# A change to a kernel

A Trainium2 kernel in raw Bass for eight cores. Each change is traced through the code before it is run; then its result is given, and at the end why.

## The inputs

From the reference program:

~~~python
D_MODEL = 1024
BATCH = 8
SEQ = 2048
DEPTH = 2
DEC_BATCH = 128
DEC_SEQ = 8
PAST_LEN = 16384
N_META = 16
D_CONV = D_MODEL
CONV_W = 31
D_POOL = D_MODEL
POOL_WINDOWS = (2, 4, 8, 16)
N_POOL_GROUPS = len(POOL_WINDOWS)
POOL_GC = D_POOL // N_POOL_GROUPS
POOL_MAX = max(POOL_WINDOWS)
D_FF = ((8 * D_MODEL // 3 + 127) // 128) * 128
FFN_CONV_W = 3
D_IN = 2 * D_CONV + D_POOL + 2 * D_MODEL
EPS = 1e-6
def setup_inputs(seed: int = 0) -> dict:
    key = jax.random.key(seed)
    ks = jax.random.split(key, 24)
    f32 = jnp.float32
    nrm = lambda k, shape, s: (jax.random.normal(k, shape, f32) * s)
    return {
        "x_prompt": nrm(ks[0], (BATCH, SEQ, D_MODEL), 1.0),
        "x_sample": nrm(ks[1], (DEC_BATCH, DEC_SEQ, D_MODEL), 1.0),
        "state_conv": nrm(ks[2], (DEPTH, DEC_BATCH, CONV_W - 1, D_CONV), 0.5),
        "state_pool": nrm(ks[3], (DEPTH, DEC_BATCH, POOL_MAX - 1, D_POOL), 1.0),
        "state_ffn": nrm(ks[4], (DEPTH, DEC_BATCH, FFN_CONV_W - 1, 2 * D_FF), 1.0),
        "meta_tokens": nrm(ks[5], (N_META, D_MODEL), 1.0),
        "norm1_g": 1.0 + nrm(ks[6], (DEPTH, D_MODEL), 0.02),
        "w_in": nrm(ks[7], (DEPTH, D_MODEL, D_IN), D_MODEL ** -0.5),
        "conv_dw": nrm(ks[8], (DEPTH, CONV_W, D_CONV), CONV_W ** -0.5),
        "conv_b": nrm(ks[9], (DEPTH, D_CONV), 0.02),
        "ln_g": 1.0 + nrm(ks[10], (DEPTH, D_CONV), 0.02),
        "ln_b": nrm(ks[11], (DEPTH, D_CONV), 0.02),
        "w_conv_out": nrm(ks[12], (DEPTH, D_CONV, D_MODEL), D_CONV ** -0.5),
        "w_pool": nrm(ks[13], (DEPTH, N_POOL_GROUPS, POOL_GC, POOL_GC), POOL_GC ** -0.5),
        "pool_scale": 1.0 + nrm(ks[14], (DEPTH, D_POOL), 0.02),
        "w_out": nrm(ks[15], (DEPTH, D_MODEL, D_MODEL), D_MODEL ** -0.5),
        "norm2_g": 1.0 + nrm(ks[16], (DEPTH, D_MODEL), 0.02),
        "w_up": nrm(ks[17], (DEPTH, D_MODEL, 2 * D_FF), D_MODEL ** -0.5),
        "ffn_dw": nrm(ks[18], (DEPTH, FFN_CONV_W, 2 * D_FF), FFN_CONV_W ** -0.5),
        "w_down": nrm(ks[19], (DEPTH, D_FF, D_MODEL), D_FF ** -0.5),
        "final_g": 1.0 + nrm(ks[20], (D_MODEL,), 0.02),
    }
~~~

## The kernel

This version passes the check below. Parts that the changes do not touch are left out, as marked.

~~~python
import numpy as np
from contextlib import ExitStack
import concourse.bass as bass
import concourse.mybir as mybir
from concourse.bass_utils import run_bass_kernel_spmd
F32 = mybir.dt.float32
BF16 = mybir.dt.bfloat16
AF = mybir.ActivationFunctionType
ALU = mybir.AluOpType
D = 1024
NCH = 8
SEQ = 2048
NMETA = 16
NSEQ = 16
DSEQ = 8
NS = NSEQ * DSEQ
NTOK = NMETA + SEQ + NS
DEPTH = 2
DFF = 2816
NF = 22
CW = 31
CJ = 8
PWIN = (2, 4, 8, 16)
EPS = 1e-6
NSLOT = 6
NRING = 6
TW = 510
MAXT = 1172
V_N1G, V_CB, V_LNG, V_LNB, V_PS, V_N2G, V_FG = 0, 2, 4, 6, 8, 10, 12
NVEC = 13
class Seg:
    def __init__(self, kind, lo, n, pc):
        self.kind, self.lo, self.n, self.pc = kind, lo, n, pc
class Tile:
    def __init__(self, idx, lo, n, segs):
        self.idx, self.lo, self.n, self.segs = idx, lo, n, segs
class Group:
    def __init__(self, idx, p0, pw, has_s):
        self.idx, self.p0, self.pw, self.has_s = idx, p0, pw, has_s
        self.first, self.last = idx == 0, has_s
        self.tg = pw + (NS if has_s else 0)
        self.tiles = [Tile(i, TW * i, TW, [Seg("P", TW * i, TW, 0)]) for i in range(pw // TW)]
        lo = TW * (pw // TW)
        segs = [Seg("P", lo, pw - lo, 0)] if lo < pw else []
        if has_s:
            segs.append(Seg("S", 0, NS, pw - lo))
        if segs:
            self.tiles.append(Tile(len(self.tiles), lo, pw - lo + (NS if has_s else 0), segs))
        self.nt = len(self.tiles)
        self.end = self.nt - 1
GROUPS = [Group(0, 0, 1020, False), Group(1, 1020, 1044, True)]
NPW = 3
NWIN = NPW + NSEQ
class Sig:
    def __init__(self, handle, name, old, step=1):
        self.sem, self.name, self.step = handle, name, step
        self.at = old.at if old else {}
        self.known, self.count = bool(old), 0
    def hit(self, key):
        self.count += self.step
        self.at[key] = self.count
        return self.sem
class Engine:
    def __init__(self, eng):
        self.e, self.seen = eng, {}
    def wait_ge(self, sig, key):
        v = sig.at[key] if sig.known else sig.at.get(key, 0)
        if v > self.seen.get(sig.name, 0):
            self.e.wait_ge(sig.sem, v)
            self.seen[sig.name] = v
SIGS = ("const zsq za zg cv zp wp gb wco ga wo ls uv ug dn "
        "sq sd sga cs zx sgb sgc lsq lm2 lln lsd av ag gl "
        "rs hn fha fsa sha glu fhz fsz shz lvar lna lu lu2 cso et ps pb pm gat xo mask dcv vt1 vt gt1 gt hw hh am xd yf gam").split()
class P:
    def __init__(self, old=None):
        self.nc = nc = bass.Bass("TRN2", target_bir_lowering=False)
        self.es = es = ExitStack()
        self.old = old
        di = lambda name, shape: nc.dram_tensor(name, shape, F32, kind="ExternalInput").ap()
        do = lambda name, shape: nc.dram_tensor(name, shape, F32, kind="ExternalOutput").ap()
        a = self.ap = {}
        a["tokens"] = di("tokens", [128, NCH * NTOK])
        a["old_conv"] = di("old_conv", [DEPTH, NSEQ, 22, D])
        a["old_pool"] = di("old_pool", [DEPTH, NSEQ, 7, D])
        a["state_conv"] = di("state_conv", [DEPTH, 128, NCH * NSEQ * 30])
        a["state_pool"] = di("state_pool", [DEPTH, 128, NCH * NSEQ * 15])
        a["state_ffn"] = di("state_ffn", [DEPTH, 128, 2 * NF * 2 * NSEQ])
        a["vectors"] = di("vectors", [128, NCH * NVEC])
# ... lines 89 to 105 left out
        sb = lambda name, shape, dt=BF16: es.enter_context(nc.sbuf_tensor(name, shape, dt))
        self.bank = [es.enter_context(nc.psum_tensor(f"bank{i}", [128, 512], F32)) for i in range(8)]
# ... lines 108 to 114 left out
        self.mask = sb("mask", [128, 32])
# ... lines 116 to 122 left out
        self.hw = sb("hw", [128, NCH, 10 * NWIN])
        self.hh = [sb(f"hh{l}", [128, NCH, 2]) for l in range(DEPTH)]
        self.sq = [sb(f"sq{i}", [128, 512]) for i in range(3)]
        self.f = [sb(f"f{i}", [128, 512], F32) for i in range(2)]
        self.wsum = [sb(f"wsum{i}", [128, 528], F32) for i in range(2)]
        self.lu = [self.f[1]] + self.wsum
        self.awid = awid = 30 + 1044 + NSEQ * 38
        with ExitStack() as one:
            self.cs = one.enter_context(nc.sbuf_tensor("cs", [128, NCH, MAXT], BF16))
            self.pm = one.enter_context(nc.sbuf_tensor("pm", [128, NCH, MAXT], BF16))
            self.sconv = one.enter_context(nc.sbuf_tensor("sconv", [128, NCH, NSEQ * 30], BF16))
            self.spool = one.enter_context(nc.sbuf_tensor("spool", [128, NCH, NSEQ * 15], BF16))
        self.act = sb("act", [128, NF, MAXT])
        with ExitStack() as two:
            sbt = lambda name, shape, dt=BF16: two.enter_context(nc.sbuf_tensor(name, shape, dt))
            self.acc = [sbt(f"acc{i}", [128, 512], F32) for i in range(4)]
            self.gl = [sbt(f"gl{i}", [128, 512], F32) for i in range(3)]
            self.accg = [sbt(f"accg{i}", [128, 512], F32) for i in range(4)]
        with ExitStack() as ahead:
            self.xa = ahead.enter_context(nc.sbuf_tensor("xahead", [128, NCH, TW], F32))
        with ExitStack() as zero:
            self.ident = zero.enter_context(nc.sbuf_tensor("ident", [128, 128], F32))
        self.zext = [sb(f"zext{i}", [128, 15 + 1044 + NSEQ * 23]) for i in range(2)]
        self.shift = [sb("shift0", [128, 4, awid])]
        self.sg = [sb(f"sg{i}", [128, 512], F32) for i in range(3)]
        with ExitStack() as five:
            self.shift.append(five.enter_context(nc.sbuf_tensor("shift1", [128, 4, awid], BF16)))
        self.lnA = sb("lnA", [128, MAXT], F32)
        self.lnB = sb("lnB", [128, MAXT], F32)
        self.lnrest = sb("lnrest", [128, 4 * awid - 4 * MAXT])
        with ExitStack() as six:
            self.tailF = [six.enter_context(nc.sbuf_tensor(f"tailF{i}", [128, 2 * NF, n], F32)) for i, n in enumerate((2, 2 * NSEQ))]
        self.tailA = [sb(f"tailA{i}", [128, NCH, n], F32) for i, n in enumerate((30, NS))]
        self.tailP = [[sb(f"tailP{i}{j}", [128, n], F32) for j in range(2)] for i, n in enumerate((15, NS))]
        self.et = sb("et", [128, 16], F32)
        self.aful = [sb(f"aext{i}", [128, 3 + awid]) for i in range(2)]
        self.dcv = [sb(f"dcv{i}", [128, CJ * 4, 32]) for i in range(2)]
        self.aext = [b[:, 3:] for b in self.aful]
        was = old.s if old else {}
        self.s = {n: Sig(es.enter_context(nc.semaphore(f"s_{n}")), n, was.get(n)) for n in SIGS}
        dma = lambda n: Sig(es.enter_context(nc.semaphore(n)), n, was.get(n), 16)
        for n in [f"wload{i}" for i in range(NSLOT)] + [f"xpart{t}{k}" for t in range(2) for k in range(4)] + ["pin", "rin0", "rin1", "rina", "xin0", "xin1", "xin2", "yout0", "yout1", "yout2", "yold0", "yold1", "xnew0", "xnew1", "cin0", "cin1", "fin0", "fin1", "pout0", "pout1", "xain", "stin", "sfin", "mout", "fout", "scopy"]:
            self.s[n] = dma(n)
        self.wload = [self.s[f"wload{i}"] for i in range(NSLOT)]
        self.rin = [self.s["rin0"], self.s["rin1"]]
# ... lines 168 to 172 left out
        self.fin = [self.s["fin0"], self.s["fin1"]]
# ... lines 174 to 182 left out
    for G in GROUPS:
# ... lines 184 to 206 left out
def xcols(G, t):
    lo = NCH * (G.p0 + t.lo)
    return slice(lo, lo + NCH * t.n)
def sview(t, G, H):
    w = H + DSEQ
    return t[:, H + G.pw:H + G.pw + NSEQ * w].rearrange("p (s w) -> p s w", w=w)
def ext(t, G, H, seg, back):
    if seg.kind == "P":
        lo = H + seg.lo - back
        return t[:, lo:lo + seg.n]
    return sview(t, G, H)[:, :, H - back:H - back + DSEQ]
def cols(b, seg):
    v = b[:, seg.pc:seg.pc + seg.n]
    return v if seg.kind == "P" else v.rearrange("p (s t) -> p s t", t=DSEQ)
def tails(G, t, H):
    out = []
    for seg in t.segs if G.last else []:
        if seg.kind == "P":
            lo = max(seg.lo, G.pw - H)
            if seg.lo + seg.n > lo:
                out.append((0, seg.pc + lo - seg.lo, seg.lo + seg.n - lo, lo - (G.pw - H)))
        else:
            out.append((1, seg.pc, seg.n, 0))
    return out
def wins(b, w, lo, hi):
    return b.rearrange("p (n k) -> p n k", k=w)[:, :, lo:hi]
def up_cols(b, t, back):
    return b[:, 2 - back:2 - back + t.n] if len(t.segs) == 1 else wins(b[:, 0:10 * NWIN], 10, 2 - back, 10 - back)
def tile_cols(b, t):
    return b[:, 0:t.n] if len(t.segs) == 1 else wins(b[:, 0:t.n], 8, 0, 8)
def mix_units(G):
    return [(2 * q + cc, t) for q in (3, 2, 1, 0) for t in G.tiles for cc in range(2)]
def merge_units(G):
    n = 6 if G.nt == 2 else 4
    return [(d, t) for t in G.tiles for d in range(n)] + [(d, t) for d in range(n, NCH) for t in G.tiles]
def by_tile(G):
    return [(d, t) for t in G.tiles for d in range(NCH)]
def up_units(G):
    return [(f, t) for t in G.tiles for f in (0, 1)] + [(f, t) for f in range(2, NF) for t in G.tiles]
def down_units(G, l):
    n = 4 if G.last and l + 1 == DEPTH else 6
    return [(d, t) for d in range(n) for t in G.tiles] + [(d, t) for t in G.tiles for d in range(n, NCH)]
LN_PLAN = {2: ((0, 8, 5, 6, 1), (7, 2, 12, 14, 1)),
           3: ((0, 8, 5, 6, 1), (7, 1, 16, 17, 1), (18, 2, 23, 25, 2))}
def ab_hook(G, t):
    return LN_PLAN[G.nt][t.idx][2]
def square_hook(G, t, c):
    return LN_PLAN[G.nt][t.idx][0] + c // LN_PLAN[G.nt][t.idx][1]
def applied(G, h):
    done = 0
    for t in G.tiles:
        first, rate = LN_PLAN[G.nt][t.idx][3:]
        n = rate * max(0, h - first + 1)
        if G.nt == 2 and h >= NCH * G.nt:
            n += h - NCH * G.nt + 1
        done += min(NCH, n)
    return done
def ahead_unit(t):
    return (4, 9, 12)[t.idx]
def store_chunk(k):
    return 2 + k
def load_unit(t, k):
    return 1 + 3 * (4 * t.idx + k)
def sq_slot(K, key):
    return K.bk.get(("sq", key), 0)
def pe_program(K):
    nc, pe, S, bk = K.nc, K.pe, K.s, K.bk
    freed = {}
    ring = [0]
    def take(name, b=None):
        if b is None:
            b = ring[0] % NRING
            ring[0] += 1
        bk[name] = b
        if b in freed:
            pe.wait_ge(*freed[b])
        return b
    def norm_sum(kind, G, l, c, t):
        i = (kind, G.idx, l, t.idx, c)
        if kind == "n1" and l == 0 and G.idx > 0:
            b = bk[("ahead", t.idx)] = take(i) if c == 0 else bk[("ahead", t.idx)]
        else:
            b = 6 + t.idx % 2
            if c == 0 and b in freed:
                pe.wait_ge(*freed[b])
        pe.wait_ge(S["sq"], i)
        nc.tensor.matmul(K.bank[b][:, 0:t.n], lhsT=K.onesD[:, :], rhs=K.sq[sq_slot(K, i)][:, 0:t.n],
                         start=(c == 0), stop=(c == NCH - 1)).then_inc(S["zsq"].hit(i), 1)
        freed[b] = (S["sd"], (kind, G.idx, l, t.idx))
    def weight(*tag):
        i = K.wi[tag]
        pe.wait_ge(K.wload[i % NSLOT], i)
        return K.wslot[i % NSLOT]
    def dense(b, w, cc, src, t, sig, key, nkc=8):
        for kc in range(nkc):
            ins = nc.tensor.matmul(K.bank[b][:, 0:t.n], lhsT=w[:, kc, 128 * cc:128 * (cc + 1)], rhs=src[:, kc, t.lo:t.lo + t.n],
                                   start=(kc == 0), stop=(kc == nkc - 1))
        ins.then_inc(S[sig].hit(key), 1)
    pe.wait_ge(S["const"], "all")
    pend = []
    for G in GROUPS:
        g, t0 = G.idx, G.tiles[0]
        for l in range(DEPTH):
# ... lines 310 to 313 left out
            for t in G.tiles:
                four = [(take((nm, g, l, c, t.idx), 6 + (nm == "zg") if (t.idx, c) == (1, 0) else None), nm, w, c)
                        for c in (0, 1) for nm, w in (("za", wa), ("zg", wg))]
                for kc in range(8):
                    pe.wait_ge(S["hn"], ("n1", g, l, t.idx, kc))
                    for b, nm, w, c in four:
                        ins = nc.tensor.matmul(K.bank[b][:, 0:t.n], lhsT=w[:, kc, 128 * c:128 * (c + 1)], rhs=K.h[:, kc, t.lo:t.lo + t.n],
# ... lines 321 to 338 left out
                        norm_sum("n1", G, l, c, G.tiles[1])
            def conv(c):
                r, w = K.shift[c % 2], K.dcv[c % 2]
                pe.wait_ge(S["dcv"], (g, l, c))
                for t in G.tiles:
                    i = (g, l, c, t.idx)
                    b = take(("cv",) + i)
                    pe.wait_ge(K.rin[c % 2], (g, l, c))
                    if c == 0:
                        pe.wait_ge(S["rina"], (g, l))
                    for seg in t.segs:
                        for j in range(CJ):
# ... lines 351 to 355 left out
            def ln_sum(c, t):
                i = (g, l, t.idx, c)
                if c == 0:
                    pe.wait_ge(*freed[6])
                    pe.wait_ge(*freed[7])
                pe.wait_ge(S["cs"], (g, l, c, t.idx))
                nc.tensor.matmul(K.bank[6][:, 0:t.n], lhsT=K.onesD[:, :], rhs=K.cs[:, c, t.lo:t.lo + t.n],
                                 start=(c == 0), stop=(c == NCH - 1))
                pe.wait_ge(S["lsq"], i)
                nc.tensor.matmul(K.bank[7][:, 0:t.n], lhsT=K.onesD[:, :], rhs=K.sq[sq_slot(K, ("ln",) + i)][:, 0:t.n],
                                 start=(c == 0), stop=(c == NCH - 1)).then_inc(S["ls"].hit(i), 1)
                freed[6] = freed[7] = (S["lvar"], (g, l, t.idx))
            for c in range(2, NCH):
# ... lines 369 to 388 left out
            for u, (d, t) in enumerate(mix_units(G)):
# ... lines 390 to 395 left out
                for c2 in range(2):
                    pe.wait_ge(S["pb"], (g, l, d - d % 2 + c2, t.idx))
                dense(b, wp, d % 2, K.pm[:, d - d % 2:d - d % 2 + 2, :], t, "wp", i, nkc=2)
                freed[b] = (S["pm"], i)
# ... lines 400 to 409 left out
            for u, (d, t) in enumerate(merge_units(G), len(mix_units(G))):
# ... lines 411 to 415 left out
                b = take(("wco",) + i)
                pe.wait_ge(S["cso"], (g, l, t.idx, NCH - 1))
                dense(b, wc, d % 2, K.cs, t, "wco", i)
                freed[b] = (S["gam"], i)
                for t2 in G.tiles[1:]:
                    for c in range(NCH):
                        if u == square_hook(G, t2, c) + 1:
                            ln_sum(c, t2)
            for d, t in by_tile(G):
                i = (g, l, d, t.idx)
                wo = weight("wo", g, l, d // 2)
                b = take(("wo",) + i)
                pe.wait_ge(S["gat"], (g, l, NCH - 1, t.idx))
                dense(b, wo, d % 2, K.pm, t, "wo", i)
                freed[b] = (S["xo"], i)
                while len(pend) > (0 if t.idx < 2 else 3):
                    norm_sum(*pend.pop(0))
                pend.append(("n2", G, l, d, t))
            def past_rows(b, fc):
                pe.wait_ge(S["sfin"], l)
                return nc.tensor.matmul(wins(K.bank[b][:, 10 * NPW:10 * NWIN], 10, 0, 2), lhsT=K.identb[:, :],
                                        rhs=wins(K.sffn[:, fc, :], 2, 0, 2), start=False, stop=True)
            def up(b, w, cc, kc, t):
                one = len(t.segs) == 1
                rhs = K.hx[:, kc, t.lo:t.lo + 2 + t.n] if one else K.hw[:, kc, :]
                return nc.tensor.matmul(K.bank[b][:, 0:2 + t.n if one else 10 * NWIN], lhsT=w[:, kc, 128 * cc:128 * (cc + 1)], rhs=rhs,
                                        start=(kc == 0), stop=(kc == 7 and one))
            wv, wg = weight("uv", g, l, 0), weight("ug", g, l, 0)
            for t in G.tiles:
                four = [(take((nm, g, l, f, t.idx), 6 + (nm == "ug") if (t.idx, f) == (1, 1) else None), nm, w, f)
                        for f in (0, 1) for nm, w in (("uv", wv), ("ug", wg))]
                if len(t.segs) > 1:
                    pe.wait_ge(S["hw"], (g, l))
                for kc in range(8):
                    pe.wait_ge(S["hn"], ("n2", g, l, t.idx, kc))
                    for b, nm, w, f in four:
                        ins = up(b, w, f, kc, t)
# ... lines 453 to 470 left out
                    if len(t.segs) > 1:
                        ins = past_rows(b, fc)
                    ins.then_inc(S[nm].hit(i), 1)
                    freed[b] = (S[done], i)
            kind, nl = ("n1", l + 1) if l + 1 < DEPTH else ("fin", 0)
            ahead = l + 1 == DEPTH and not G.last
            for u, (d, t) in enumerate(down_units(G, l)):
                i = (g, l, d, t.idx)
                b = take(("dn",) + i)
                for kc in range(NF):
                    if kc in (0, NF - 2, NF - 1):
                        pe.wait_ge(S["am"], (g, l, max(kc, NF - 3), t.idx))
                    w = weight("dn", g, l, d // 2, kc // 8)
                    ins = nc.tensor.matmul(K.bank[b][:, 0:t.n], lhsT=w[:, kc % 8, 128 * (d % 2):128 * (d % 2 + 1)],
                                           rhs=K.act[:, kc, t.lo:t.lo + t.n], start=(kc == 0), stop=(kc == NF - 1))
                    while kc == 8 and pend and t.idx < 2:
                        norm_sum(*pend.pop(0))
                ins.then_inc(S["dn"].hit(i), 1)
                freed[b] = (S["xd"], i)
                if t.idx < 2:
                    pend.append((kind, G, nl, d, t))
                if ahead:
                    for t2 in GROUPS[g + 1].tiles:
                        if u == ahead_unit(t2):
                            for c in range(NCH):
                                norm_sum("n1", GROUPS[g + 1], 0, c, t2)
            pend += [(kind, G, nl, c, t) for t in G.tiles[2:] for c in range(NCH)]
            while pend and kind == "fin" and G.last:
                norm_sum(*pend.pop(0))
def pair(a, G, t, k):
    lo = NCH * (G.p0 + t.lo) + 2 * k * t.n
    return a[:, lo:lo + 2 * t.n].rearrange("p (c n) -> p c n", n=t.n)
def shifted(queue, landed, key, K, G, c, groups):
    wid = 30 + G.pw + (NSEQ * 38 if G.has_s else 0)
    for q in groups:
        for sh in range(4):
            queue.dma_start(out=K.shift[c % 2][32 * sh:32 * sh + 32, q, 0:wid],
                            in_=K.aful[c % 2][32 * q:32 * q + 32, 3 - sh:3 - sh + wid]).then_inc(landed.hit(key), 16)
def act_program(K):
    nc, act, S, bk = K.nc, K.act_e, K.s, K.bk
    sqs, sgs, accs, accgs, gls, rss = [], [], [], [], [], []
    def square(key, src, n, sig):
        i = len(sqs)
        if i >= 3:
            act.wait_ge(*sqs[i - 3])
        bk[("sq", key)] = i % 3
        nc.scalar.activation(out=K.sq[i % 3][:, 0:n], in_=src, func=AF.Square).then_inc(S[sig].hit(key[1:] if sig == "lsq" else key), 1)
        sqs.append((S["ls"], key[1:]) if sig == "lsq" else (S["zsq"], key))
    def square_x(kind, G, l, c, t):
        square((kind, G.idx, l, t.idx, c), K.x[:, c, t.lo:t.lo + t.n], t.n, "sq")
    def root(kind, G, l, t):
        i = (kind, G.idx, l, t.idx)
        act.wait_ge(S["zsq"], i + (NCH - 1,))
        if kind == "n2":
            act.wait_ge(S["lna"], (G.idx, l, G.end))
        b = bk.get(("ahead", t.idx), 0) if kind == "n1" and l == 0 and G.idx > 0 else 6 + t.idx % 2
        nc.scalar.activation(out=K.f[0][:, 0:t.n], in_=K.bank[b][:, 0:t.n], func=AF.Ln,
                             bias=K.epsc[:, 0:1]).then_inc(S["sd"].hit(i), 1)
        act.wait_ge(S["sd"], i)
        if rss:
            k, G0, l0, t0_ = rss[-1]
            act.wait_ge(*((S["yf"], (G0, t0_, NCH - 1)) if k == "fin" else (S["hn"], rss[-1] + (NCH - 1,))))
        if kind == "n2":
            act.wait_ge(S["cso"], (G.idx, l, G.end, NCH - 1))
        nc.scalar.activation(out=K.f[1][:, 0:t.n], in_=K.f[0][:, 0:t.n], func=AF.Exp, scale=-0.5).then_inc(S["rs"].hit(i), 1)
        rss.append(i)
    def gate(src, name, sig, done, i, n, half=False):
        k = len(sgs)
        if k >= 3:
            act.wait_ge(*sgs[k - 3])
        act.wait_ge(S[src], i)
        bk[("sg", name) + i] = k % 3
        nc.scalar.activation(out=K.sg[k % 3][:, 0:n], in_=K.bank[bk.get((src,) + i, 0)][:, 0:n],
                             func=AF.Tanh if half else AF.Sigmoid, scale=0.5 if half else 1.0).then_inc(S[sig].hit(i), 1)
        sgs.append((S[done], i))
    act.wait_ge(S["const"], "all")
    for G in GROUPS:
        g, t0 = G.idx, G.tiles[0]
        for l in range(DEPTH):
            def pooled(p, t):
# ... lines 551 to 553 left out
                if p < 6:
                    act.wait_ge(S["pb"], (g, l, p + 2, G.end))
                    if not G.last:
                        act.wait_ge(S["shz"], (g, l, p + 2))
                elif l > 0 or g > 0:
                    act.wait_ge(S["hn"], ("n1", g, l, G.end, NCH - 1))
                for kind, pl, m, tl in tails(G, t, 15):
                    if p < 6:
# ... lines 562 to 569 left out
            def conv_out(c):
                for t in G.tiles:
                    i = (g, l, c, t.idx)
                    act.wait_ge(S["cv"], i)
                    nc.scalar.activation(out=K.cs[:, c, t.lo:t.lo + t.n], in_=K.bank[bk.get(("cv",) + i, 0)][:, 0:t.n], func=AF.Identity,
                                         bias=K.vecs[:, c, V_CB + l:V_CB + l + 1]).then_inc(S["cs"].hit(i), 1)
                square_c(c, t0)
            def square_c(c, t):
                act.wait_ge(S["cs"], (g, l, c, t.idx))
                square(("ln", g, l, t.idx, c), K.cs[:, c, t.lo:t.lo + t.n], t.n, "lsq")
            for t in G.tiles:
# ... lines 581 to 590 left out
                        square_x("n1", G, l, c, G.tiles[1])
# ... lines 592 to 594 left out
                for p in (7, 6):
                    pooled(p, t)
            act.wait_ge(S["fha"], (g, l, 0))
            if G.has_s:
                act.wait_ge(S["fsa"], (g, l, 0))
            act.wait_ge(S["glu"], (g, l, 0, G.end))
            shifted(nc.scalar, S["rina"], (g, l), K, G, 0, (2, 3))
            act.wait_ge(S["pin"], "vecs")
            for c in range(2, NCH):
                for t in G.tiles:
                    gate("zg", "a", "sga", "glu", (g, l, c, t.idx), t.n)
                if l == 0 and g > 0:
                    for t in GROUPS[g - 1].tiles:
                        for k in range(4):
                            if c == store_chunk(k):
                                act.wait_ge(S["yf"], (g - 1, t.idx, 2 * k + 1))
                                nc.scalar.dma_start(out=pair(K.ap["y"], GROUPS[g - 1], t, k), in_=K.x[:, 2 * k:2 * k + 2, t.lo:t.lo + t.n]
                                                    ).then_inc(K.yold[t.idx].hit(k), 16)
# ... lines 613 to 616 left out
            def ln_work():
# ... lines 618 to 630 left out
                for t in G.tiles:
                    i = (g, l, t.idx)
                    if h == ab_hook(G, t):
                        act.wait_ge(S["ls"], i + (NCH - 1,))
                        nc.scalar.activation(out=K.lnB[:, t.lo:t.lo + t.n], in_=K.bank[6][:, 0:t.n], func=AF.Copy)
                        nc.scalar.activation(out=K.f[0][:, 0:t.n], in_=K.bank[6][:, 0:t.n], func=AF.Square).then_inc(S["lm2"].hit(i), 1)
                    if h == ab_hook(G, t) + 1:
                        act.wait_ge(S["lvar"], i)
                        nc.scalar.activation(out=K.f[0][:, 0:t.n], in_=K.f[0][:, 0:t.n], func=AF.Ln,
                                             bias=K.epsc[:, 0:1]).then_inc(S["lln"].hit(i), 1)
# ... lines 641 to 646 left out
            def ln_apply(j):
                t, c = G.tiles[j // NCH], j % NCH
                i = (g, l, t.idx, c)
                act.wait_ge(S["lu2"], i)
                nc.scalar.activation(out=K.cs[:, c, t.lo:t.lo + t.n], in_=K.lu[j % 3][:, 0:t.n], func=AF.Silu,
                                     scale=K.vecs[:, c, V_LNG + l:V_LNG + l + 1],
                                     bias=K.vecs[:, c, V_LNB + l:V_LNB + l + 1]).then_inc(S["cso"].hit(i), 1)
            act.wait_ge(S["pin"], "vecs")
            conv_out(6)
# ... lines 656 to 663 left out
            for d, t in by_tile(G):
                act.wait_ge(S["xo"], (g, l, d, t.idx))
                square_x("n2", G, l, d, t)
                if d == NCH - 1:
# ... lines 668 to 676 left out
            def gelu(f, t):
                i = (g, l, f, t.idx)
                k = len(gls)
                if k >= 3:
                    act.wait_ge(*gls[k - 3])
                bk[("gl",) + i] = k % 3
                act.wait_ge(S["gt"], i)
                nc.scalar.activation(out=K.gl[k % 3][:, 0:t.n], in_=K.accg[bk.get(("accg",) + i, 0)][:, 0:t.n],
                                     func=AF.Gelu_apprx_tanh).then_inc(S["gl"].hit(i), 1)
                gls.append((S["am"], i))
# ... lines 687 to 726 left out
def dve_program(K):
    nc, dve, S, bk = K.nc, K.dve, K.s, K.bk
    hns, wsums = [], []
    def norm_chunk(kind, G, l, t, c, x):
        i = (kind, G.idx, l, t.idx)
        v = {"n1": V_N1G + l, "n2": V_N2G + l, "fin": V_FG}[kind]
        dve.wait_ge(S["rs"], i)
        sig, key = ("yf", (G.idx, t.idx, c)) if kind == "fin" else ("hn", i + (c,))
        out, rstd = x if kind == "fin" else K.h[:, c, t.lo:t.lo + t.n], K.f[1][:, 0:t.n]
        if kind == "n2" and len(t.segs) > 1:
            out, x, rstd = wins(K.hw[:, c, :], 10, 2, 10), wins(x, 8, 0, 8), wins(rstd, 8, 0, 8)
        nc.vector.scalar_tensor_tensor(out=out, in0=x, scalar=K.vecs[:, c, v:v + 1], in1=rstd, op0=ALU.mult,
                                       op1=ALU.mult).then_inc(S[sig].hit(key), 1)
        if c == NCH - 1:
            hns.append((S[sig], key))
    def norm_part(kind, G, l, t, chunks):
        for c in chunks:
            norm_chunk(kind, G, l, t, c, K.x[:, c, t.lo:t.lo + t.n])
    def norm(kind, G, l, t, ahead=False):
        for c in range(NCH):
            norm_chunk(kind, G, l, t, c, K.xa[:, c, 0:t.n] if ahead else K.x[:, c, t.lo:t.lo + t.n])
    def past(G, buf, H, hist, sig, key):
        if G.first:
            ins = nc.vector.memset(buf[:, 0:H], 0.0)
        else:
            ins = nc.vector.tensor_copy(out=buf[:, 0:H], in_=hist)
        ins.then_inc(S[sig].hit(key), 1)
    def past_samples(G, l, buf, H, state, sig, key):
        dve.wait_ge(S["stin"], ("p", l))
        nc.vector.tensor_copy(out=sview(buf, G, H)[:, :, 0:H], in_=state.rearrange("p (s r) -> p s r", r=H)).then_inc(S[sig].hit(key), 1)
    def matrices(G, l, c):
        dve.wait_ge(K.cin[l], "cw")
        if c > 1:
            dve.wait_ge(S["cv"], (G.idx, l, c - 2, G.end))
        nc.vector.tensor_tensor(out=K.dcv[c % 2][:], in0=K.mask[:].unsqueeze(1).to_broadcast([128, CJ * 4, 32]),
                                in1=K.cw[l][:, c, :].unsqueeze(2).to_broadcast([128, CJ * 4, 32]),
                                op=ALU.mult).then_inc(S["dcv"].hit((G.idx, l, c)), 1)
    def past_a(G, l, c):
        if c > 1:
            dve.wait_ge(K.rin[c % 2], (G.idx, l, c - 2))
            if c == 2:
                dve.wait_ge(S["rina"], (G.idx, l))
            if not G.last:
                dve.wait_ge(S["sha"], (G.idx, l, c - 2))
        if G.idx > 0:
            dve.wait_ge(S["sha"], (G.idx - 1, l, c))
        nc.vector.memset(K.aful[c % 2][:, 0:3], 0.0)
        past(G, K.aext[c % 2], 30, K.hista[l][:, c, :], "fha", (G.idx, l, c))
# ... lines 775 to 783 left out
        ps = K.vecs[:, d, V_PS:V_PS + DEPTH]
        nc.vector.tensor_scalar(out=ps, in0=ps, scalar1=1.0 / PWIN[d // 2], scalar2=None, op0=ALU.mult).then_inc(S["et"].hit(("scale", d)), 1)
    dve.wait_ge(S["et"], ("scale", NCH - 1))
    for G in GROUPS:
        g = G.idx
        for l in range(DEPTH):
            def past_z(p):
                if p < 6 and not G.last:
                    dve.wait_ge(S["shz"], (g, l, p + 2))
                if g > 0:
                    dve.wait_ge(S["shz"], (g - 1, l, p))
                past(G, K.zext[p % 2], 15, K.histz[l][:, p, :], "fhz", (g, l, p))
            def gated(c, t):
                i = (g, l, c, t.idx)
                dve.wait_ge(S["za"], i)
                dve.wait_ge(S["sga"], i)
                ba, s, ae = K.bank[bk.get(("za",) + i, 0)], K.sg[bk.get(("sg", "a") + i, 0)], K.aext[c % 2]
                for kind, pl, m, tl in tails(G, t, 30):
                    nc.vector.tensor_tensor(out=K.tailA[kind][:, c, tl:tl + m], in0=ba[:, pl:pl + m], in1=s[:, pl:pl + m], op=ALU.mult)
                for seg in t.segs:
                    ins = nc.vector.tensor_tensor(out=ext(ae, G, 30, seg, 0), in0=cols(ba, seg), in1=cols(s, seg), op=ALU.mult)
                ins.then_inc(S["glu"].hit(i), 1)
            def keep_a(c):
                if not G.last:
                    dve.wait_ge(S["glu"], (g, l, c, G.end))
                    nc.vector.tensor_copy(out=K.hista[l][:, c, :], in_=K.aext[c % 2][:, G.pw:G.pw + 30]).then_inc(S["sha"].hit((g, l, c)), 1)
            def keep_z(p):
                if not G.last:
                    dve.wait_ge(S["zx"], (g, l, p, G.end))
                    nc.vector.tensor_copy(out=K.histz[l][:, p, :], in_=K.zext[p % 2][:, G.pw:G.pw + 15]).then_inc(S["shz"].hit((g, l, p)), 1)
# ... lines 814 to 845 left out
                        nc.vector.tensor_tensor(out=o, in0=a, in1=b, op=ALU.add).then_inc(S["ps"].hit(key), 1)
# ... lines 847 to 914 left out
            def ln_work():
                h = hook[0]
                hook[0] += 1
                for t in G.tiles:
                    i = (g, l, t.idx)
                    if h == ab_hook(G, t):
                        dve.wait_ge(S["lm2"], i)
                        dve.wait_ge(S["ls"], i + (NCH - 1,))
                        nc.vector.tensor_tensor(out=K.f[0][:, 0:t.n], in0=K.bank[7][:, 0:t.n], in1=K.f[0][:, 0:t.n],
                                                op=ALU.subtract).then_inc(S["lvar"].hit(i), 1)
                    if h == ab_hook(G, t) + 1:
                        dve.wait_ge(S["lsd"], i)
                        B = K.lnB[:, t.lo:t.lo + t.n]
                        nc.vector.scalar_tensor_tensor(out=B, in0=B, scalar=-1.0,
                                                       in1=K.lnA[:, t.lo:t.lo + t.n], op0=ALU.mult,
                                                       op1=ALU.mult).then_inc(S["lna"].hit(i), 1)
                while hook[1] < min(applied(G, h), NCH * G.nt):
                    ln_apply(hook[1])
                    hook[1] += 1
            def ln_apply(j):
                t, c = G.tiles[j // NCH], j % NCH
                i = (g, l, t.idx, c)
                dve.wait_ge(S["lna"], (g, l, t.idx))
                if j >= 3:
                    dve.wait_ge(S["cso"], (g, l, G.tiles[(j - 3) // NCH].idx, (j - 3) % NCH))
                else:
                    dve.wait_ge(*hns[-1])
                    dve.wait_ge(*wsums[-1])
                u_ = K.lu[j % 3]
                nc.vector.tensor_tensor(out=u_[:, 0:t.n], in0=K.cs[:, c, t.lo:t.lo + t.n], in1=K.lnA[:, t.lo:t.lo + t.n],
                                        op=ALU.mult).then_inc(S["lu"].hit(i), 1)
                dve.wait_ge(S["lu"], i)
                nc.vector.tensor_tensor(out=u_[:, 0:t.n], in0=u_[:, 0:t.n], in1=K.lnB[:, t.lo:t.lo + t.n],
                                        op=ALU.add).then_inc(S["lu2"].hit(i), 1)
            for d, t in mix_units(G):
                if d % 2:
                    for d2 in (d - 1, d):
# ... lines 952 to 954 left out
                        nc.vector.scalar_tensor_tensor(out=K.pm[:, d2, t.lo:t.lo + t.n], in0=K.sg[bk.get(("sg", "b") + i, 0)][:, 0:t.n],
                                                       scalar=1.0, in1=K.bank[bk.get(("wp",) + i, 0)][:, 0:t.n], op0=ALU.add,
                                                       op1=ALU.mult).then_inc(S["pm"].hit(i), 1)
                ln_work()
            for d, t in merge_units(G):
# ... lines 960 to 963 left out
                nc.vector.scalar_tensor_tensor(out=s, in0=s, scalar=1.0, in1=K.bank[bk.get(("wco",) + i, 0)][:, 0:t.n], op0=ALU.add,
                                               op1=ALU.mult).then_inc(S["gam"].hit(i), 1)
                dve.wait_ge(S["gam"], i)
                dve.wait_ge(S["pm"], i)
                nc.vector.scalar_tensor_tensor(out=pm, in0=pm, scalar=K.vecs[:, d, V_PS + l:V_PS + l + 1], in1=s, op0=ALU.mult,
                                               op1=ALU.add).then_inc(S["gat"].hit(i), 1)
                ln_work()
            if not G.first:
                dve.wait_ge(S["hh"], (g - 1, l))
                nc.vector.tensor_copy(out=K.hx[:, :, 0:2], in_=K.hh[l][:])
            for d, t in by_tile(G):
                i = (g, l, d, t.idx)
                x = K.x[:, d, t.lo:t.lo + t.n]
                if l == 0 and g > 0:
                    dve.wait_ge(*((K.xnew[t.idx], 3) if t.idx <= GROUPS[g - 1].end else (K.xin[t.idx], g)))
                dve.wait_ge(S["wo"], i)
                nc.vector.scalar_tensor_tensor(out=x, in0=K.bank[bk.get(("wo",) + i, 0)][:, 0:t.n], scalar=0.5, in1=x, op0=ALU.mult,
                                               op1=ALU.add).then_inc(S["xo"].hit(i), 1)
                if t.idx > 0 and d > 0:
                    b = G.tiles[t.idx - 1]
                    for c in {2: (0,), 3: (1, 2), 4: (3,), 5: (4, 5), 6: (6,), 7: (7,)}.get(d, ()):
                        norm_chunk("n2", G, l, b, c, K.x[:, c, b.lo:b.lo + b.n])
            t = G.tiles[-1]
            dve.wait_ge(S["xo"], (g, l, NCH - 1, t.idx))
            norm("n2", G, l, t)
            dve.wait_ge(S["hn"], ("n2", g, l, t.idx, NCH - 1))
            if not G.last:
                nc.vector.tensor_copy(out=K.hh[l][:], in_=K.hx[:, :, G.pw:G.pw + 2]).then_inc(S["hh"].hit((g, l)), 1)
            else:
                nc.vector.tensor_copy(out=K.hw[:, :, 0:2], in_=K.hx[:, :, t.lo:t.lo + 2])
                for w in range(1, NPW):
                    ins = nc.vector.tensor_copy(out=K.hw[:, :, 10 * w:10 * w + 2], in_=K.hw[:, :, 10 * w - 2:10 * w])
                ins.then_inc(S["hw"].hit((g, l)), 1)
            dve.wait_ge(K.fin[l], "fw")
            def tap(side, name, fc, t, back, sig, key):
                a = tile_cols(K.acc[bk.get(("acc",) + key, 0)] if name == "acc" else K.accg[bk.get(("accg",) + key, 0)], t)
                nc.vector.scalar_tensor_tensor(out=a, in0=up_cols(K.bank[bk.get((side,) + key, 0)], t, back),
                                               scalar=K.fw[l][:, fc, 2 - back:3 - back], in1=a, op0=ALU.mult,
                                               op1=ALU.add).then_inc(S[sig].hit(key), 1)
            for f, t in up_units(G):
                i = (g, l, f, t.idx)
# ... lines 1005 to 1007 left out
                tap("ug", "accg", NF + f, t, 1, "gt1", i)
                dve.wait_ge(S["vt1"], i)
                tap("uv", "acc", f, t, 2, "vt", i)
                dve.wait_ge(S["gt1"], i)
                tap("ug", "accg", NF + f, t, 2, "gt", i)
            kind, nl = ("n1", l + 1) if l + 1 < DEPTH else ("fin", 0)
            ahead = l + 1 == DEPTH and not G.last
            for u, (d, t) in enumerate(down_units(G, l)):
                i = (g, l, d, t.idx)
                x = K.x[:, d, t.lo:t.lo + t.n]
                dve.wait_ge(S["dn"], i)
                nc.vector.tensor_tensor(out=x, in0=K.bank[bk.get(("dn",) + i, 0)][:, 0:t.n], in1=x, op=ALU.add).then_inc(S["xd"].hit(i), 1)
                if ahead:
                    for t2 in GROUPS[g + 1].tiles:
# ... lines 1022 to 1037 left out
def pool_program(K):
    nc, pool, S = K.nc, K.pool, K.s
    P_ = nc.gpsimd
    P_.memset(K.ident[:], 0.0).then_inc(S["const"].hit("zero"), 1)
    pool.wait_ge(S["const"], "zero")
    P_.affine_select(out=K.ident[:], in_=K.ident[:], pattern=[[-1, 128]], compare_op=ALU.not_equal, fill=1.0, base=0,
                     channel_multiplier=1).then_inc(S["const"].hit("ident"), 1)
    pool.wait_ge(S["const"], "ident")
    P_.tensor_copy(out=K.identb[:], in_=K.ident[:])
    P_.memset(K.onesD[:], 1.0 / D)
    for g, win in enumerate(PWIN):
        P_.memset(K.rr[g][:], 1.0).then_inc(S["const"].hit(("r", g)), 1)
        pool.wait_ge(S["const"], ("r", g))
        for t in range(win - 1):
            P_.memset(K.rr[g][:, t:t + 1], float(win) / (t + 1))
    P_.memset(K.epsc[:], EPS).then_inc(S["const"].hit("all"), 1)
    def load_weight(i):
        tag, src, nkc = K.plan[i]
        if i >= NSLOT:
            kind, g, l, q = K.plan[i - NSLOT][0][0:4]
            pool.wait_ge(S[kind], (g, l, 2 * q if kind == "zp" else 2 * q + 1, GROUPS[g].end))
        P_.dma_start(out=K.wslot[i % NSLOT][:, 0:nkc, :].rearrange("p c n -> p (c n)"),
                     in_=src[:, 0:256 * nkc]).then_inc(K.wload[i % NSLOT].hit(i), 16)
    units = [(g, l, f, t) for g in range(len(GROUPS)) for l in range(DEPTH) for f, t in up_units(GROUPS[g])]
    place = {(g, l, f, t.idx): n for n, (g, l, f, t) in enumerate(units)}
    done = [0]
    def gate(n):
        g, l, f, t = units[n]
        i = (g, l, f, t.idx)
        pool.wait_ge(S["vt"], i)
        pool.wait_ge(S["gl"], i)
        P_.tensor_tensor(out=K.act[:, f, t.lo:t.lo + t.n], in0=K.acc[K.bk.get(("acc",) + i, 0)][:, 0:t.n],
                         in1=K.gl[K.bk.get(("gl",) + i, 0)][:, 0:t.n], op=ALU.mult).then_inc(S["am"].hit(i), 1)
    def gate_before(i):
        if i < NSLOT:
            return
        kind, g, l, q = K.plan[i - NSLOT][0][0:4]
        if kind in ("uv", "ug"):
            last = place[(g, l, 2 * q + 1, GROUPS[g].end)]
        elif kind == "dn" and q == 0:
            last = place[(g, l, NF - 1, GROUPS[g].end)] + 1
        else:
            return
        while done[0] < last:
            gate(done[0])
            done[0] += 1
    for i, (tag, _, _) in enumerate(K.plan):
        kind, g, l, q = tag[0:4]
        if i == 0:
            pool.wait_ge(K.xpart[0][1], 0)
        if i == 3:
            pool.wait_ge(K.xpart[1][3], 0)
        gate_before(i)
        if (kind, q) == ("za", 1) and GROUPS[g].has_s:
            pg, pl_ = (g, l - 1) if l else (g - 1, DEPTH - 1)
            if pg >= 0:
                pool.wait_ge(S["dn"], (pg, pl_, NCH - 1, GROUPS[pg].end))
            P_.dma_start(out=K.sconv[:].rearrange("p c n -> p (c n)"), in_=K.ap["state_conv"][l]).then_inc(S["stin"].hit(("c", l)), 16)
            P_.dma_start(out=K.spool[:].rearrange("p c n -> p (c n)"), in_=K.ap["state_pool"][l]).then_inc(S["stin"].hit(("p", l)), 16)
            P_.dma_start(out=K.sffn[:].rearrange("p c n -> p (c n)"), in_=K.ap["state_ffn"][l]).then_inc(S["sfin"].hit(l), 16)
        load_weight(i)
    while done[0] < len(units):
        gate(done[0])
        done[0] += 1
def sp_program(K):
    nc, sp, S, a = K.nc, K.sp, K.s, K.ap
    v3 = lambda t: t.rearrange("p c n -> p (c n)")
    def load_parts(t):
        lo = NCH * t.lo
        for k in range(4):
            nc.sync.dma_start(out=K.x[:, 2 * k:2 * k + 2, t.lo:t.lo + t.n],
                              in_=a["tokens"][:, lo + 2 * k * t.n:lo + 2 * (k + 1) * t.n].rearrange("p (c n) -> p c n", n=t.n)
                              ).then_inc(K.xpart[t.idx][k].hit(0), 16)
    def store_y(G, t, k):
        sp.wait_ge(S["yf"], (G.idx, t.idx, 4 * k + 3))
        lo = NCH * (G.p0 + t.lo) + 4 * k * t.n
        nc.sync.dma_start(out=a["y"][:, lo:lo + 4 * t.n].rearrange("p (c n) -> p c n", n=t.n),
                          in_=K.x[:, 4 * k:4 * k + 4, t.lo:t.lo + t.n]).then_inc(K.yout[t.idx].hit((G.idx, k)), 16)
    nc.sync.dma_start(out=v3(K.vecs[:]), in_=a["vectors"][:, :]).then_inc(S["pin"].hit("vecs"), 16)
    load_parts(GROUPS[0].tiles[0])
    nc.sync.dma_start(out=v3(K.cw[0][:]), in_=a["conv_dw"][0]).then_inc(K.cin[0].hit("cw"), 16)
    sp.wait_ge(K.wload[1], 1)
    load_parts(GROUPS[0].tiles[1])
    nc.sync.dma_start(out=v3(K.fw[0][:]), in_=a["ffn_dw"][0]).then_inc(K.fin[0].hit("fw"), 16)
    nc.sync.dma_start(out=v3(K.cw[1][:]), in_=a["conv_dw"][1]).then_inc(K.cin[1].hit("cw"), 16)
    nc.sync.dma_start(out=v3(K.fw[1][:]), in_=a["ffn_dw"][1]).then_inc(K.fin[1].hit("fw"), 16)
    for G in GROUPS:
        g = G.idx
        for l in range(DEPTH):
            for c in range(NCH):
                if c > 1:
                    sp.wait_ge(S["cv"], (g, l, c - 2, G.end))
                sp.wait_ge(S["fha"], (g, l, c))
                if G.has_s:
                    sp.wait_ge(S["fsa"], (g, l, c))
                sp.wait_ge(S["glu"], (g, l, c, G.end))
                shifted(nc.sync, K.rin[c % 2], (g, l, c), K, G, c, (0, 1) if c == 0 else (0, 1, 2, 3))
                if G.last:
                    p = 7 - c
                    sp.wait_ge(S["zx"], (g, l, p, G.end))
                    nc.sync.dma_start(out=a["npp"][l][:, 15 * p:15 * p + 15], in_=K.tailP[0][p % 2][:]).then_inc(K.pout[p % 2].hit((l, p, 0)), 16)
                    nc.sync.dma_start(out=a["nps"][l][:, NS * p:NS * p + NS], in_=K.tailP[1][p % 2][:]).then_inc(K.pout[p % 2].hit((l, p)), 16)
# ... lines 1140 to 1142 left out
            if G.last:
                nc.sync.dma_start(out=a["ncp"][l], in_=v3(K.tailA[0][:])).then_inc(S["mout"].hit(("ncp", l)), 16)
                nc.sync.dma_start(out=a["ncs"][l], in_=v3(K.tailA[1][:])).then_inc(S["mout"].hit(("ncs", l)), 16)
                sp.wait_ge(S["ag"], (g, l, NF - 1, G.end))
                nc.sync.dma_start(out=a["nfp"][l], in_=v3(K.tailF[0][:])).then_inc(S["fout"].hit(("nfp", l)), 16)
                nc.sync.dma_start(out=a["nfs"][l], in_=v3(K.tailF[1][:])).then_inc(S["fout"].hit(("nfs", l)), 16)
            elif l + 1 == DEPTH:
                N = GROUPS[g + 1]
                for t in N.tiles:
                    if t.idx > G.end:
                        nc.sync.dma_start(out=K.x[:, :, t.lo:t.lo + t.n], in_=a["tokens"][:, xcols(N, t)].rearrange("p (c n) -> p c n", n=t.n)
                                          ).then_inc(K.xin[t.idx].hit(N.idx), 16)
                sp.wait_ge(S["am"], (g, l, NF - 1, G.end))
                for t in N.tiles:
                    if t.idx > 0:
                        sp.wait_ge(S["hn"], ("n1", N.idx, 0, t.idx - 1, NCH - 1))
                    nc.sync.dma_start(out=K.xa[:, :, 0:t.n], in_=a["tokens"][:, xcols(N, t)].rearrange("p (c n) -> p c n", n=t.n)
                                      ).then_inc(S["xain"].hit(t.idx), 16)
# ... lines 1161 to 1172 left out
def emit(old=None):
    K = P(old)
    pe_program(K)
    act_program(K)
    dve_program(K)
    pool_program(K)
    sp_program(K)
    K.es.close()
    return K
def build():
    return emit(emit(None)).nc
# ... lines 1184 to 1188 left out
    def chunks(v):
        v = f(v)
        lead, (r, c) = v.shape[:-2], v.shape[-2:]
        v = np.moveaxis(v.reshape(lead + (r, c // 128, 128)), -1, -3)
        return f(np.swapaxes(v, -1, -2).reshape(lead + (128, c // 128 * r)))
    def blocks(w):
        w = f(w)
        d, r, c = w.shape
        return f(w.reshape(d, r // 128, 128, c // 256, 256).transpose(0, 3, 2, 1, 4).reshape(d, c // 256, 128, r // 128 * 256))
    def unchunk(v, r):
        lead = v.shape[:-2]
        v = v.reshape(lead + (128, -1, r))
        return np.moveaxis(v, -3, -1).swapaxes(-3, -2).reshape(lead + (r, -1))
# ... lines 1202 to 1241 left out
~~~

## The check

Each version is built for the chip and then run in the instruction-level simulator with its race detector on. The run must end, and the outputs must be finite and agree with the reference within bounds. A version can fail by a data race, a semaphore race, a deadlock, NaN or inf, wrong values, a read of memory that it has not written, or a refusal by the build. The simulator fills memory that was never written with NaN and refuses most reads of bytes that still belong to an earlier tile.

## Change 1, to the kernel above

~~~diff
--- before.py
+++ after.py
@@ -70,7 +70,7 @@
             self.seen[sig.name] = v
 SIGS = ("const zsq za zg cv zp wp gb wco ga wo ls uv ug dn "
         "sq sd sga cs zx sgb sgc lsq lm2 lln lsd av ag gl "
-        "rs hn fha fsa sha glu fhz fsz shz lvar lna lu lu2 cso et ps pb pm gat xo mask dcv vt1 vt gt1 gt hw hh am xd yf gam").split()
+        "rs hn fha fsa sha glu fhz fsz shz lvar lna lu lu2 cso et ps pb pm gat xo mask dcv vt1 vt gt1 gt hw hh am xd yf gam na").split()
 class P:
     def __init__(self, old=None):
         self.nc = nc = bass.Bass("TRN2", target_bir_lowering=False)
@@ -149,7 +149,7 @@
             self.shift.append(five.enter_context(nc.sbuf_tensor("shift1", [128, 4, awid], BF16)))
         self.lnA = sb("lnA", [128, MAXT], F32)
         self.lnB = sb("lnB", [128, MAXT], F32)
-        self.lnrest = sb("lnrest", [128, 4 * awid - 4 * MAXT])
+        self.nacc = [sb(f"nacc{i}", [128, TW], F32) for i in range(2)]
         with ExitStack() as six:
             self.tailF = [six.enter_context(nc.sbuf_tensor(f"tailF{i}", [128, 2 * NF, n], F32)) for i, n in enumerate((2, 2 * NSEQ))]
         self.tailA = [sb(f"tailA{i}", [128, NCH, n], F32) for i, n in enumerate((30, NS))]
@@ -248,6 +248,9 @@
     return [(d, t) for d in range(n) for t in G.tiles] + [(d, t) for t in G.tiles for d in range(n, NCH)]
 LN_PLAN = {2: ((0, 8, 5, 6, 1), (7, 2, 12, 14, 1)),
            3: ((0, 8, 5, 6, 1), (7, 1, 16, 17, 1), (18, 2, 23, 25, 2))}
+NADD = 6
+def added(kind, G, l, t):
+    return t.idx < 2 and not (kind == "n1" and l == 0)
 def ab_hook(G, t):
     return LN_PLAN[G.nt][t.idx][2]
 def square_hook(G, t, c):
@@ -283,15 +286,21 @@
         return b
     def norm_sum(kind, G, l, c, t):
         i = (kind, G.idx, l, t.idx, c)
+        first = NADD - 1 if added(kind, G, l, t) else 0
+        if c < first:
+            return
         if kind == "n1" and l == 0 and G.idx > 0:
             b = bk[("ahead", t.idx)] = take(i) if c == 0 else bk[("ahead", t.idx)]
         else:
             b = 6 + t.idx % 2
-            if c == 0 and b in freed:
+            if c == first and b in freed:
                 pe.wait_ge(*freed[b])
-        pe.wait_ge(S["sq"], i)
+        if added(kind, G, l, t) and c == NADD - 1:
+            pe.wait_ge(S["na"], i)
+        else:
+            pe.wait_ge(S["sq"], i)
         nc.tensor.matmul(K.bank[b][:, 0:t.n], lhsT=K.onesD[:, :], rhs=K.sq[sq_slot(K, i)][:, 0:t.n],
-                         start=(c == 0), stop=(c == NCH - 1)).then_inc(S["zsq"].hit(i), 1)
+                         start=(c == first), stop=(c == NCH - 1)).then_inc(S["zsq"].hit(i), 1)
         freed[b] = (S["sd"], (kind, G.idx, l, t.idx))
     def weight(*tag):
         i = K.wi[tag]
@@ -509,15 +518,15 @@
 def act_program(K):
     nc, act, S, bk = K.nc, K.act_e, K.s, K.bk
     sqs, sgs, accs, accgs, gls, rss = [], [], [], [], [], []
-    def square(key, src, n, sig):
+    def square(key, src, n, sig, early=False):
         i = len(sqs)
         if i >= 3:
             act.wait_ge(*sqs[i - 3])
         bk[("sq", key)] = i % 3
         nc.scalar.activation(out=K.sq[i % 3][:, 0:n], in_=src, func=AF.Square).then_inc(S[sig].hit(key[1:] if sig == "lsq" else key), 1)
-        sqs.append((S["ls"], key[1:]) if sig == "lsq" else (S["zsq"], key))
+        sqs.append((S["ls"], key[1:]) if sig == "lsq" else (S["na" if early else "zsq"], key))
     def square_x(kind, G, l, c, t):
-        square((kind, G.idx, l, t.idx, c), K.x[:, c, t.lo:t.lo + t.n], t.n, "sq")
+        square((kind, G.idx, l, t.idx, c), K.x[:, c, t.lo:t.lo + t.n], t.n, "sq", added(kind, G, l, t) and c < NADD - 1)
     def root(kind, G, l, t):
         i = (kind, G.idx, l, t.idx)
         act.wait_ge(S["zsq"], i + (NCH - 1,))
@@ -1068,6 +1077,20 @@
         pool.wait_ge(S["gl"], i)
         P_.tensor_tensor(out=K.act[:, f, t.lo:t.lo + t.n], in0=K.acc[K.bk.get(("acc",) + i, 0)][:, 0:t.n],
                          in1=K.gl[K.bk.get(("gl",) + i, 0)][:, 0:t.n], op=ALU.mult).then_inc(S["am"].hit(i), 1)
+    adds, last_add = [], []
+    def add_squares(count):
+        for _ in range(min(count, len(adds))):
+            kind, G, l, c, t = adds.pop(0)
+            i = (kind, G.idx, l, t.idx, c)
+            sq, acc = K.sq[sq_slot(K, i)][:, 0:t.n], K.nacc[t.idx][:, 0:t.n]
+            if last_add:
+                pool.wait_ge(*last_add.pop())
+            pool.wait_ge(S["sq"], i)
+            if c == 0:
+                P_.tensor_copy(out=acc, in_=sq).then_inc(S["na"].hit(i), 1)
+            else:
+                P_.tensor_tensor(out=sq if c == NADD - 1 else acc, in0=acc, in1=sq, op=ALU.add).then_inc(S["na"].hit(i), 1)
+            last_add.append((S["na"], i))
     def gate_before(i):
         if i < NSLOT:
             return
@@ -1088,6 +1111,19 @@
         if i == 3:
             pool.wait_ge(K.xpart[1][3], 0)
         gate_before(i)
+        G = GROUPS[g]
+        if (kind, q) == ("uv", 1):
+            adds += [("n2", G, l, c, t) for c, t in by_tile(G) if t.idx < 2 and c < NADD]
+            add_squares(NADD + 2)
+        elif (kind, q) in (("ug", 1), ("uv", 2)):
+            add_squares(2)
+        elif kind == "dn" and tag[4] == 0 and q > 1:
+            if q == 2:
+                nk, nl = ("n1", l + 1) if l + 1 < DEPTH else ("fin", 0)
+                adds += [(nk, G, nl, c, t) for c, t in down_units(G, l) if t.idx < 2 and c < NADD]
+            add_squares(2 * (q - 1))
+        elif kind == "za" and q < 2:
+            add_squares(4 - 2 * q)
         if (kind, q) == ("za", 1) and GROUPS[g].has_s:
             pg, pl_ = (g, l - 1) if l else (g - 1, DEPTH - 1)
             if pg >= 0:
@@ -1099,6 +1135,7 @@
     while done[0] < len(units):
         gate(done[0])
         done[0] += 1
+    add_squares(len(adds))
 def sp_program(K):
     nc, sp, S, a = K.nc, K.sp, K.s, K.ap
     v3 = lambda t: t.rearrange("p c n -> p (c n)")
~~~

### Trace

1. The diff, hunk by hunk.
 - `SIGS` gains the semaphore `na`, step 1.
 - `lnrest` becomes `nacc0` and `nacc1`, `[128, 510]` F32.
 - `NADD = 6` and `added` pick tiles 0 and 1 of every norm except `n1` at layer 0.
 - `norm_sum` (PE, banks 6 and 7) returns for c < 5 on added tiles, waits on `na` at c = 5, and starts accumulation there.
 - `square` and `square_x` (ACT) free slots `sq0..2` on `na` instead of `zsq` when c < 5.
 - `add_squares` (Pool) reads `sq` and writes `nacc`, then `sq` at c = 5.
 - The Pool weight loop calls it before certain loads, and once after the loop.

2. Space. With `awid` = 30 + 1044 + 608 = 1682, `lnrest` held 4·1682 − 4·1172 = 2040 bf16, or 4080 bytes. `nacc` holds 2·510·4 = 4080 bytes. The layout after it is unmoved.

3. `nacc` overlays the tail of `shift1`, since `five` closes before `lnA`. Could a shift DMA overwrite a live sum? For n2, the first Pool write waits on `sq`, which follows `xo`, which follows `wo` on PE, after every conv read; MATMULs complete in order by the Trainium skill's TensorE page. For `n1` at l = 1, the next write of `shift1` waits on `glu` of c = 1, which needs `za`, which needs `hn`, which needs `zsq` of c = 7, behind `na` of c = 5. Those are ordered. For `fin` of group 0 the ACT order lies partly in omitted lines 687 to 726.

4. Operands. Pool reads F32 and bf16 in SBUF and writes SBUF; no PSUM operand appears. `acc` is first written by `tensor_copy` at c = 0, before any read. Consecutive adds wait on `last_add`, so the read-after-write on `acc` is covered. At c = 5 the sum goes in place into the `sq` slot; its `sqs` entry is `zsq`, so ACT reuses the slot only after PE has read it. For c < 5 the entry is `na` of the same key, incremented after Pool has read the slot. The bf16 rounding of one sum of six squares is small.

5. PSUM start. Tile 0 uses bank 6 and tile 1 bank 7. `start=(c == first)` clears at c = 5, and c = 6 and c = 7 add. The bank-free wait moves to `c == first` too. Accumulation is whole.

6. Liveness of n2 in group 0, two tiles. At the `("uv", 1)` load, `by_tile` gives adds t0 c0..5, t1 c0..5, and `add_squares(8)` issues t0 c0..5 and t1 c0, c1. PE needs `na` for (t0, c5) in the iteration (d=6, t0), and Pool can reach it. ACT's square for c = 3 waits on `na` of c = 0, already issued. The uv1 load then waits on an earlier slot user. If the plan follows PE use (wo0..3, uv0, ug0, uv1), six entries back is wo0: `pool.wait_ge(S[kind], (g, l, ..., 2 * q + 1, GROUPS[g].end))` means `wo` (d=1, t1). PE reaches that before (d=6, t1). No cycle here.

7. Group 1. pw = 1044 gives tiles of 510, 510 and 24 + 128 = 152, so `end` = 2. Does the same order still work? On PE, `for d, t in by_tile(G)` runs tile 0, tile 1, tile 2. The line `while len(pend) > (0 if t.idx < 2 else 3)` empties `pend` throughout tile 1. At (d=6, t1), `pend` holds (n2, t1, c5); `norm_sum` executes `pe.wait_ge(S["na"], i)`, the twelfth add. PE cannot start tile 2 before it.

8. Pool at that time. The first eight adds are done. `load_weight` for uv1 comes next in program order and waits on `wo` with t = 2 (d = 1 if the entry is wo0). That increment comes from PE's tile 2, which lies behind the wait of step 7. The remaining adds, t1 c2..c5, are issued only at `("ug", 1)` and `("uv", 2)`, after this load. So Pool waits for PE and PE for Pool.

9. `weight_plan` is left out; can another order avoid the cycle? Tile-major use of `wo` needs all four `wo` weights held until tile 2, and uv0 and ug0 belong to units used before uv1. Those are six entries ahead of uv1, with `NSLOT = 6`. Hence some `wo` entry sits at i − 6 or earlier, and either uv1 or an earlier load takes its slot and waits on `wo` with t = 2. No reasonable order avoids it: the only assumption is that uv0 and ug0 are planned before uv1.

10. ACT offers no way out. The square of (t1, c5) waits on `na` of (t1, c2), which Pool has not issued. Nothing else increments `na`.

11. Down projection in group 0, layer 0. Adds run (d, t) for d = 0..5. Loads `dn` q=2 and q=3, part 0, issue 2 and 4 adds; `za` q=0 issues 4, reaching c4; c5 comes at `za` q=1. If the plan ends dn2.0 to dn3.2 and then za0, za0's load waits on entry dn2.0, meaning `dn` (d=5, t1). PE in unit (5, t1) pops (c5, t0) at `kc == 8` and waits on `na` before that unit's `then_inc`. That is a second cycle, earlier in the run, dependent on the omitted plan.

12. Weighing. The overlay of step 3, where it can be traced, the slots, the operands and the accumulation hold. The cycle of steps 7 to 9 holds on every schedule, because each wait is in program order on its queue; step 11 probably stops the run even earlier. No data fault was found ahead of either. The forecast is that PE, ACT and Pool wait on each other for ever.

Verdict before the run: it deadlocks (chance of passing: 4 in 100).

### Result

The version deadlocked.

~~~text
DeadlockException: Deadlock detected!
simulate(): machine quiescent with 5 timeline(s) still parked — deadlock:
  Core 0: PE waits for PL, PL waits for PE.
  Core 0: PE is stuck at I-2899 (EventSemaphore, just before kernel.py:302): s_na (Sem161) is 22 and must be >= 23. PL I-24666 (TensorTensor, kernel.py:1092) would add 1, but comes 6 instructions after I-24660, where PL is stuck; 73 more instructions would add to it.
  Core 0: PL is stuck at I-24660 (EventSemaphore, just before kernel.py:1068): s_dn (Sem114) is 11 and must be >= 12. PE I-2913 (Matmult, kernel.py:493) would add 1, but comes 14 instructions after I-2899, where PE is stuck; 68 more instructions would add to it.
  Core 0: DVE is stuck at I-20524 (EventSemaphore, just before kernel.py:1028): s_dn (Sem114) is 11 and must be >= 12. PE I-2913 (Matmult, kernel.py:493) would add 1, but comes 14 instructions after I-2899, where PE is stuck; 68 more instructions would add to it.
  Core 0: SP is stuck at I-25947 (EventSemaphore, just before kernel.py:516): s_glu (Sem134) is 16 and must be >= 19. DVE I-20553 (TensorTensor, kernel.py:813) would add 1, but comes 29 instructions after I-20524, where DVE is stuck; 63 more instructions would add to it.
  Core 0: ACT is stuck at I-16207 (EventSemaphore, just before kernel.py:526): s_xd (Sem158) is 11 and must be >= 12. DVE I-20525 (TensorTensor, kernel.py:1028) would add 1, but comes 1 instruction after I-20524, where DVE is stuck; 68 more instructions would add to it.
~~~

## Trying a fix

Step 11: PE lacks `s_na` 23, add (c5, t0), while PL's load lacks `s_dn` 12, unit (5, t1). Every remaining add must precede the `za` 0 load, which likely waits for that unit anyway. Steps 7 and 8 hold the same slip: three-tile groups need twelve adds before `uv` 1.

~~~diff
--- before.py
+++ after.py
@@ -1115,5 +1115,5 @@
         if (kind, q) == ("uv", 1):
             adds += [("n2", G, l, c, t) for c, t in by_tile(G) if t.idx < 2 and c < NADD]
-            add_squares(NADD + 2)
+            add_squares(NADD + 2 if G.nt == 2 else 2 * NADD)
         elif (kind, q) in (("ug", 1), ("uv", 2)):
             add_squares(2)
@@ -1123,6 +1123,6 @@
                 adds += [(nk, G, nl, c, t) for c, t in down_units(G, l) if t.idx < 2 and c < NADD]
             add_squares(2 * (q - 1))
-        elif kind == "za" and q < 2:
-            add_squares(4 - 2 * q)
+        elif (kind, q) == ("za", 0):
+            add_squares(len(adds))
         if (kind, q) == ("za", 1) and GROUPS[g].has_s:
             pg, pl_ = (g, l - 1) if l else (g - 1, DEPTH - 1)
~~~

The ten adds behind `s_na` 22 include the four of the `za` 0 hook, so that hook precedes the blocked load; its last two adds need only weights already loaded. In group 1 the twelve n2 adds need only tiles 0 and 1. No space or count total changes. The risk lies in left-out ACT and PE lines, chiefly around the ahead squares and `fin`, where a hidden cycle or race could show. Chance of passing: 84 in 100.

The patched version passed the check.

The run confirms that both hunks together remove the deadlock and leave no race or wrong value in the simulator; the patched version was not run on a chip. It does not prove either hunk alone. The patch cures the fault. "Every remaining add must precede" is too strong: only the first had to. The twelfth now precedes the `za` 0 load too. Popping c = 5 on PE after the `then_inc` of unit (5, t1) would open this cycle only in a group of two tiles. With three tiles a load that takes the slot of a `dn` q = 2 entry waits for unit (5, t2), so (c5, t0) would have to be popped after that unit's increment.

## Why change 1 failed

The deciding rule is the code's: each queue runs its waits in order, and Pool issues both the adds and the slot-gated loads. Before the change PE waited only for ACT's squares there, which needed nothing from Pool's later work, so a late load could not hold a norm sum. A chip would hang too: the Trainium skill's hang page names unsatisfiable semaphore waits.

The trace in hindsight. The forecast was right. Step 11 decided it, and step 12 guessed correctly that its cycle would come first. Only step 12's wording is loose: it puts ACT among the engines that wait on each other, while the message's cycle is PE and Pool alone and ACT waits behind DVE.

Steps 7 to 9 name a second cycle, in group 1's n2. The failing run stopped before it, and no run tried it alone. Step 9 rests on the left-out `weight_plan`, and step 11 also assumed its order. The patched version issues all 12 adds before the `uv` 1 load when a group has three tiles, and it passed. The failing run settles step 6 for layer 0: group 0's n2 got past 12 adds.

To carry over. When work is moved onto a queue that also issues slot-gated loads, count at each load how many items were issued and check that the consumer waits for none of the later items before it raises the semaphore that the load waits for.
